# A change to a kernel

A Trainium2 kernel in Tile. Each change is traced through the code before it is run; then its result is given, and at the end why.

## The inputs

From the reference program:

~~~python
D_MODEL = 1024
BATCH = 1
SEQ = 1024
DEPTH = 1
CHUNK = 64
Q_BLOCK = 128
NORM_EPS = 1e-6
GDN_HEADS = 4
GDN_HEAD_DIM = 128
GDN_WIDTH = GDN_HEADS * GDN_HEAD_DIM
CONV_WIDTH = 4
MLA_HEADS = 8
MLA_NOPE_DIM = 64
MLA_ROPE_DIM = 32
MLA_V_DIM = 64
MLA_Q_RANK = 256
MLA_KV_RANK = 128
MLA_WIDTH = MLA_HEADS * MLA_V_DIM
ROPE_THETA = 10000.0
MIX_WIDTH = GDN_WIDTH + MLA_WIDTH
D_FF = 4 * D_MODEL
IN_SIZES = (GDN_WIDTH, GDN_WIDTH, GDN_WIDTH, GDN_WIDTH, GDN_HEADS, GDN_HEADS,
            MLA_Q_RANK, MLA_KV_RANK, MLA_ROPE_DIM)
IN_WIDTH = 4 * GDN_WIDTH + 2 * GDN_HEADS + MLA_Q_RANK + MLA_KV_RANK + MLA_ROPE_DIM
CONV_WIDTH_2 = 512
CONV_GROUPS = 8
CONV_TAPS = 3
N_HEADS = 8
HEAD_DIM = 64
ATTN_WIDTH = N_HEADS * HEAD_DIM
D_FF_2 = 4 * D_MODEL
N_MOD = 6
EPS = 1e-6
IN_COLS = 3 * CONV_WIDTH_2 + 3 * ATTN_WIDTH + 2 * D_MODEL
_drawn_inputs = setup_inputs
def setup_inputs(seed=0):
    out = dict(first_inputs(seed))
    for name, value in second_inputs(seed + 1).items():
        if name != "x":
            out[name + "_2"] = value
    return out
def setup_inputs(seed=0):
    import zlib
    import numpy as np
    out = dict(_drawn_inputs(seed))
    spreads = {}
    factors = {'q_norm': 3.555,
     'b_ada_2': 5.437,
     'g_post_mix_2': 4.236,
     'g_pre_mlp_2': 4.196,
     'g_post_mlp_2': 4.137}
    for name, (base, spread) in spreads.items():
        noise = np.random.default_rng([zlib.crc32(name.encode()), seed]).standard_normal(out[name].shape)
        drawn = base * np.exp(spread * noise) if base else spread * noise
        out[name] = __import__('jax').numpy.asarray(drawn.astype(out[name].dtype))
    for name, factor in factors.items():
        out[name] = (out[name] * factor).astype(out[name].dtype)
    return out
~~~

## The kernel

This version passes the check below. Parts that the changes do not touch are left out, as marked.

~~~python
import numpy as np
from contextlib import ExitStack, contextmanager
import concourse.bass as bass
import concourse.tile as tile
from concourse import mybir
from concourse._compat import with_exitstack
F32 = mybir.dt.float32
F32R = mybir.dt.float32r
I32 = mybir.dt.int32
AF = mybir.ActivationFunctionType
ALU = mybir.AluOpType
AX = mybir.AxisListType
PSUM = bass.MemoryType.PSUM
DRAM = bass.MemoryType.DRAM
P = 128
S = 1024
D = 1024
NT = S // P
KT = D // P
EPS = 1e-6
LEVELS = (1, 2, 4, 8, 16, 32, 64)
C_ID = 0
C_ONE = 128
C_LE = 256
C_GT = 384
C_ST = 512
C_LV = 640
C_FR = C_LV + 128 * len(LEVELS)
C_END = C_FR + 16
R_PRE1, R_FFN1, R_PRE2, R_MLP2 = 0, 8, 16, 24
R_QN, R_KVN, R_CW1, R_CW2, R_C, R_END = 32, 34, 35, 83, 95, 103
def constants():
    i = np.arange(P)
    c = np.zeros((P, C_END), np.float32)
    c[:, C_ID:C_ID + P] = i[:, None] == i[None, :]
    c[:, C_ONE:C_ONE + P] = 1.0
    c[:, C_LE:C_LE + P] = i[:, None] <= i[None, :]
    c[:, C_GT:C_GT + P] = i[:, None] > i[None, :]
    c[:, C_ST:C_ST + P] = i[:, None] < i[None, :]
    for n, s in enumerate(LEVELS):
        j, k = i[:, None], i[None, :]
        c[:, C_LV + n * P:C_LV + (n + 1) * P] = (
            (j // (2 * s) == k // (2 * s)) & (j % (2 * s) < s) & (k % (2 * s) >= s))
    c[:, C_FR:] = np.float32(10000.0) ** (-np.arange(0, 32, 2, dtype=np.float32) / np.float32(32))
    return c
def r32(ap):
    return ap.bitcast(F32)
@with_exitstack
def tile_two_blocks(ctx: ExitStack, tc: tile.TileContext, I, out, stop_at=None, dbg=None):
    nc = tc.nc
    PE, ACT, DVE, POOL, SP = nc.tensor, nc.scalar, nc.vector, nc.gpsimd, nc.sync
    dbg = dbg or {}
    mark = dbg.get("mark", lambda label: None)
    const = ctx.enter_context(tc.tile_pool(name="const", bufs=1))
    sm = ctx.enter_context(tc.tile_pool(name="sm", bufs=4))
    wp = ctx.enter_context(tc.tile_pool(name="wp", bufs=2))
    dr = ctx.enter_context(tc.tile_pool(name="dr", bufs=1, space=DRAM))
    ps = {}
    @contextmanager
    def banks(**sizes):
        with ExitStack() as es:
            for nm, n in sizes.items():
                ps[nm] = es.enter_context(tc.tile_pool(name="ps_" + nm, bufs=n, space=PSUM, reuse_waits="tile"))
            yield
    def sbuf(name, bufs):
        return tc.tile_pool(name=name, bufs=bufs, reuse_waits="tile")
    def interleave(*streams):
        live = [[0.0, n, g, float(total)] for n, (g, total) in enumerate(streams)]
        while live:
            live.sort(key=lambda e: e[:2])
            e = live[0]
            try:
                e[0] += next(e[2]) / e[3]
            except StopIteration:
                live.pop(0)
    def scratch(name, shape):
        return dr.tile(list(shape), F32, name=name)
    x_dr = [scratch(f"xres{i}", (S, D)) for i in range(3)]
    qkv_dr = scratch("qkv_dr", (1536, S))
    gate_dr = scratch("gate_dr", (S, 512))
    mq_dr = [scratch(f"mq{i}", (8, 96, S)) for i in range(2)]
    mk_dr = [scratch(f"mk{i}", (512, S)) for i in range(2)]
    mr_dr = [scratch(f"mr{i}", (32, S)) for i in range(2)]
    mv_dr = [scratch(f"mv{i}", (S, 512)) for i in range(2)]
    sq_dr = [scratch(f"sq{i}", (512, S)) for i in range(2)]
    sk_dr = [scratch(f"sk{i}", (512, S)) for i in range(2)]
    sv_dr = [scratch(f"sv{i}", (S, 512)) for i in range(2)]
    yc_dr = [scratch(f"yc{i}", (512, S)) for i in range(2)]
    so_dr = [scratch(f"so{i}", (512, S)) for i in range(2)]
    sig_dr = scratch("sig", (2 * D, S))
    mod_dr = scratch("mod", (6, D))
    mrg_dr = [scratch(f"mrg{i}", (D, S)) for i in range(2)]
    mix_dr = [scratch(f"mix{i}", (D, S)) for i in range(2)]
    def mm_tile(n=512, name="mm"):
        t = ps["mm"].tile([P, 512], F32, name=name, tag="mm")
        return t[:, :n]
    def tr_tile(name="tr"):
        return ps["tr"].tile([P, 512], F32, name=name, tag="tr")
    def mm3(ps, parts):
        n, last = 0, 3 * len(parts) - 1
        for lh, ll, rh, rl in parts:
            for l, r in ((lh, rh), (lh, rl), (ll, rh)):
                PE.matmul(ps, l, r, start=n == 0, stop=n == last)
                n += 1
    def split(hi, lo, src, scale=None):
        if scale is None:
            ACT.copy(hi, src)
            DVE.tensor_tensor(out=lo, in0=src, in1=r32(hi), op=ALU.subtract)
        else:
            ACT.activation(hi, src, AF.Identity, scale=scale)
            DVE.scalar_tensor_tensor(out=lo, in0=src, scalar=scale, in1=r32(hi), op0=ALU.mult, op1=ALU.subtract)
    def load_w(src, a, n):
        raw = wp.tile([P, 2112], F32, name="w_raw", tag="w_raw", bufs=1)[:, :a * n]
        wh = wp.tile([P, 2112], F32R, name="w_hi", tag="w_hi")[:, :a * n]
        wl = wp.tile([P, 2112], F32R, name="w_lo", tag="w_lo")[:, :a * n]
        v = lambda t: t.rearrange("p (a n) -> p a n", a=a)
        SP.dma_start(v(raw), src)
        split(wh, wl, raw)
        return v(wh), v(wl)
    def w_cols(w, c0, n):
        return load_w(w[:, c0:c0 + n].rearrange("(k p) n -> p k n", p=P), w.shape[0] // P, n)
    def rsqrt(ssq, scale, eps, n=1, name="rs"):
        v = sm.tile([P, n], F32, name=name + "v")
        r = sm.tile([P, n], F32, name=name + "r")
        a = sm.tile([P, n], F32, name=name + "a")
        o = sm.tile([P, n], F32, name=name + "o")
        DVE.tensor_scalar(v, ssq, float(scale), float(eps), ALU.mult, ALU.add)
        ACT.activation(r, v, AF.Ln)
        ACT.activation(r, r, AF.Exp, scale=-0.5)
        DVE.scalar_tensor_tensor(out=a, in0=v, scalar=-0.5, in1=r, op0=ALU.mult, op1=ALU.mult)
        DVE.tensor_tensor(out=a, in0=a, in1=r, op=ALU.mult)
        DVE.scalar_tensor_tensor(out=o, in0=a, scalar=1.5, in1=r, op0=ALU.add, op1=ALU.mult)
        return o
    def log1pexp_nabs(t, src):
        ACT.activation(t, src, AF.Abs)
        ACT.activation(t, t, AF.Exp, scale=-1.0)
        ACT.activation(t, t, AF.Ln, bias=1.0)
    def sigmoid(t, src):
        log1pexp_nabs(t, src)
        DVE.scalar_tensor_tensor(out=t, in0=src, scalar=0.0, in1=t, op0=ALU.min, op1=ALU.subtract)
        ACT.activation(t, t, AF.Exp)
    def bcast_row(dst, vec, n):
        SP.dma_start(dst, vec.rearrange("(o n) -> o n", o=1).broadcast_to([P, n]))
    cst = const.tile([P, C_LE], F32, name="cst")
# ... lines 145 to 147 left out
    vec = const.tile([P, R_END], F32, name="vec")
    def col(r):
        return vec[:, r:r + 1]
    with sbuf("setup", 1) as st, banks(tr=1):
        rows = st.tile([R_END, P], F32, name="rows")
        for r, nm, k in ((R_PRE1, "mix_pre_norm", 8), (R_FFN1, "ffn_pre_norm", 8), (R_PRE2, "g_pre_mix_2", 8),
                         (R_MLP2, "g_pre_mlp_2", 8), (R_QN, "q_norm", 2), (R_KVN, "kv_norm", 1), (R_C, "c_2", 8)):
            SP.dma_start(rows[r:r + k, :], I[nm][0].rearrange("(k p) -> k p", p=P))
        SP.dma_start(rows[R_CW1:R_CW1 + 48, :], I["conv_w"][0].rearrange("t (i p) -> (t i) p", p=P))
        SP.dma_start(rows[R_CW2:R_CW2 + 12, :], I["conv_w_2"][0].rearrange("t (i p) -> (t i) p", p=P))
        pt = tr_tile()
        PE.transpose(pt[:, :R_END], rows, ident[:R_END, :R_END])
        ACT.copy(vec, pt[:, :R_END])
    def norm_to_hT(t, xt, xn, hh, hl, g0, bias=None, tmp_pool=None):
        tok = slice(t * P, (t + 1) * P)
        ssq = sm.tile([P, 1], F32, name="nssq")
        ACT.activation(xn, xt, AF.Square, accum_out=ssq)
        rs = rsqrt(ssq, 1.0 / D, EPS, name="nrs")
        POOL.tensor_scalar(xn, xt, rs, 1.0, ALU.mult, ALU.mult)
        for g in range(2):
            pt = tr_tile()
            for j in range(4):
                PE.transpose(pt[:, j * P:(j + 1) * P], xn[:, (4 * g + j) * P:(4 * g + j + 1) * P], ident)
            if bias is None:
                for j in range(4):
                    k = 4 * g + j
                    split(hh[:, k, tok], hl[:, k, tok], pt[:, j * P:(j + 1) * P], scale=g0[:, k:k + 1])
            else:
                tm = tmp_pool.tile([P, 4, P], F32, name="hmod", bufs=1)
                for j in range(4):
                    k = 4 * g + j
                    ACT.activation(tm[:, j, :], pt[:, j * P:(j + 1) * P], AF.Identity,
                                   scale=g0[:, k:k + 1], bias=bias[:, k:k + 1])
                ks = slice(4 * g, 4 * g + 4)
                POOL.tensor_scalar(hh[:, ks, tok], tm, 1.0, 1.0, ALU.mult, ALU.mult)
                DVE.tensor_tensor(out=hl[:, ks, tok], in0=tm, in1=r32(hh[:, ks, tok]), op=ALU.subtract)
    def new_hT(pool):
        return (pool.tile([P, KT, S], F32R, name="h_hi"), pool.tile([P, KT, S], F32R, name="h_lo"))
    def tok_major(ps, t, h, w):
        tok = slice(t * P, (t + 1) * P)
        mm3(ps, [(h[0][:, k, tok], h[1][:, k, tok], w[0][:, k, :], w[1][:, k, :]) for k in range(w[0].shape[1])])
    def feat_major(ps, c0, sl, h, w):
        mm3(ps, [(w[0][:, k, c0:c0 + P], w[1][:, k, c0:c0 + P], h[0][:, k, sl], h[1][:, k, sl])
                 for k in range(w[0].shape[1])])
    def block1_projections():
        with sbuf("hT1", 1) as hp, sbuf("pa", 2) as pa, sbuf("pa1", 1) as p1, banks(mm=5, tr=3):
            h = new_hT(hp)
            mark("proj.rot")
            fr = p1.tile([P, 16], F32, name="freq")
            SP.dma_start(fr, I["cst"][:, C_FR:C_FR + 16])
            posi = p1.tile([P, NT], I32, name="posi")
            SP.dma_start(posi, I["positions"][0].rearrange("(t p) -> p t", p=P))
            posf = p1.tile([P, NT], F32, name="posf")
            DVE.tensor_copy(posf, posi)
            ang = p1.tile([P, NT, 2, 16], F32, name="ang")
            kk = p1.tile([P, NT, 2, 16], F32, name="angk")
            cs = p1.tile([P, NT, 4, 16], F32, name="cs")
# ... lines 205 to 207 left out
            MAGIC = 12582912.0
            INV2PI = 0.15915494309189535
            DVE.tensor_scalar(kk[:, :, 0, :], ang[:, :, 0, :], INV2PI, 0.25, ALU.mult, ALU.add)
            DVE.tensor_scalar(kk[:, :, 1, :], ang[:, :, 1, :], INV2PI, None, ALU.mult)
            DVE.tensor_scalar(kk, kk, MAGIC, None, ALU.add)
# ... lines 213 to 216 left out
            PIF = 3.1415925
# ... lines 218 to 224 left out
            csF = p1.tile([P, S], F32, name="csF")
# ... lines 226 to 230 left out
            gnorm = p1.tile([P, P], F32, name="gnorm")
            bcast_row(gnorm, I["gdn_out_norm"][0], P)
            dtb = p1.tile([P, 4], F32, name="dtb")
            bcast_row(dtb, I["dt_bias"][0], 4)
            nega = p1.tile([P, 4], F32, name="nega")
# ... lines 236 to 242 left out
            gab = p1.tile([P, NT, 8], F32, name="gab")
            cqT = [p1.tile([P, 2, S], F32R, name=f"cqT{i}") for i in range(2)]
            ckT = [p1.tile([P, S], F32R, name=f"ckT{i}") for i in range(2)]
            def norm_in(t):
                xt = pa.tile([P, D], F32, name="xt")
                SP.dma_start(xt, I["x"][0][t * P:(t + 1) * P, :])
                xn = pa.tile([P, D], F32, name="xn", bufs=1)
                norm_to_hT(t, xt, xn, h[0], h[1], vec[:, R_PRE1:R_PRE1 + 8])
            def low_rank(t):
# ... lines 252 to 256 left out
                junk = pa.tile([P, 256], F32, name="cjunk", bufs=1)
                ssq = sm.tile([P, 2], F32, name="cssq")
# ... lines 259 to 261 left out
                cn = pa.tile([P, 416], F32, name="cqn")
# ... lines 263 to 265 left out
                tk = pa.tile([P, 32], F32, name="krtmp")
# ... lines 267 to 271 left out
            def low_rank_T(t, cn):
# ... lines 273 to 280 left out
                krT = [pa.tile([32, P], F32R, name=f"krT{i}") for i in range(2)]
# ... lines 282 to 293 left out
            za = p1.tile([P, NT, 4], F32, name="za")
            tl = p1.tile([P, NT, 4], F32, name="tl")
# ... lines 296 to 302 left out
            def w_tiles():
                return (wp.tile([P, 2112], F32, name="w_raw", tag="w_raw", bufs=1),
                        wp.tile([P, 2112], F32R, name="w_hi", tag="w_hi"),
                        wp.tile([P, 2112], F32R, name="w_lo", tag="w_lo"))
            def q_up():
# ... lines 308 to 317 left out
                for hd in range(8):
                    for sl in halves:
                        ps = mm_tile()
                        mm3(ps, [(qh[:, k, hd, :], ql[:, k, hd, :], cqT[0][:, k, sl], cqT[1][:, k, sl]) for k in range(2)])
                        oh = pa.tile([P, 512], F32R, name="koh")[:96]
                        ol = pa.tile([P, 512], F32R, name="kol")[:96]
                        split(oh[:64], ol[:64], ps[:64])
                        t1 = pa.tile([P, 512], F32, name="qt1", bufs=1)
                        t2 = pa.tile([P, 512], F32, name="qt2", bufs=1)
# ... lines 327 to 333 left out
            def spill2(dst, rows, cols, ps):
                oh = pa.tile([P, 512], F32R, name="koh")
                ol = pa.tile([P, 512], F32R, name="kol")
                split(oh, ol, ps)
                SP.dma_start(dst[0][rows, cols], r32(oh))
                SP.dma_start(dst[1][rows, cols], r32(ol))
# ... lines 340 to 360 left out
            def gate(c):
                w = w_cols(w_in, 1536 + 256 * c, 256)
                for t in range(NT):
                    ps = mm_tile(256)
                    tok_major(ps, t, h, w)
                    sg = pa.tile([P, 256], F32, name="gsig")
                    sigmoid(sg, ps)
                    DVE.tensor_tensor(out=sg, in0=sg, in1=ps, op=ALU.mult)
                    s3 = sg.rearrange("p (a b) -> p a b", a=2)
                    POOL.tensor_tensor(out=s3, in0=s3, in1=gnorm.unsqueeze(1).to_broadcast([P, 2, P]), op=ALU.mult)
                    SP.dma_start(gate_dr[t * P:(t + 1) * P, c * 256:(c + 1) * 256], sg)
                    yield 2.6
# ... lines 373 to 375 left out
            for sb in (2, 3, 0, 1, 4, 5):
                w = w_cols(w_in, 256 * sb, 256)
                for j in range(2):
                    i = 2 * sb + j
                    xp = pa.tile([P, 3 + S], F32, name="xpad", bufs=1)
# ... lines 381 to 385 left out
                    ac = pa.tile([P, S], F32, name="cacc")
# ... lines 387 to 390 left out
                    tm = pa.tile([P, S], F32, name="ctmp")
# ... lines 392 to 394 left out
    def gdn(gp, g1):
        cm = g1.tile([P, C_FR - C_LE], F32, name="gmask")
        SP.dma_start(cm, I["cst"][:, C_LE:C_FR])
        LE = cm[:, 0:P]
        GT = cm[:, P:2 * P]
        ST = cm[:, 2 * P:3 * P]
        LV = [cm[:, (3 + n) * P:(4 + n) * P] for n in range(len(LEVELS))]
        def s4(v, sl):
            return v[:, sl].unsqueeze(2).to_broadcast([P, sl.stop - sl.start, P])
        def b4(m, sl):
            return m.unsqueeze(1).to_broadcast([P, sl.stop - sl.start, P])
        PAIRS = (slice(0, 2), slice(2, 4))
        ALL = slice(0, 4)
        def tl(name, bufs=1):
            return gp.tile([P, 4, P], F32, name=name, bufs=bufs)
        def pst():
            return ps["g"].tile([P, 4, P], F32, name="gps", tag="g")
        def pairs(mm, ev):
            p = pst()
            for sl in PAIRS:
                for hd in range(sl.start, sl.stop):
                    mm(p[:, hd, :], hd)
                ev(p[:, sl, :], sl)
        def mm(lhs, rhs, ev):
            pairs(lambda o, hd: PE.matmul(o, lhs[:, hd, :], rhs[:, hd, :], start=True, stop=True), ev)
        def tp(src, ev):
            pairs(lambda o, hd: PE.transpose(o, src[:, hd, :], ident), ev)
        def to(dst, eng=ACT):
            if eng is ACT:
                return lambda p, sl: ACT.copy(dst[:, sl, :], p)
            return lambda p, sl: DVE.tensor_copy(dst[:, sl, :], p)
        def times(dst, fac, eng=DVE):
            return lambda p, sl: eng.tensor_tensor(out=dst[:, sl, :], in0=p, in1=fac(sl), op=ALU.mult)
        def minus(dst):
            return lambda p, sl: DVE.tensor_tensor(out=dst[:, sl, :], in0=dst[:, sl, :], in1=p, op=ALU.subtract)
        state = g1.tile([P, 4, P], F32, name="state")
        POOL.memset(state, 0.0)
        qkv_v = qkv_dr.rearrange("(a h d) s -> a d h s", a=3, h=4)
        def chunk(c):
# ... lines 434 to 452 left out
            ex = sm.tile([P, 12], F32, name="gexp")
# ... lines 454 to 483 left out
            PT = tl("g_PT" + pc)
            mm(knT, qT, times(PT, lambda sl: dts[:, sl]))
            yield 0.9
            AT = tl("g_AT" + pc)
            mm(knT, kbT, times(AT, lambda sl: dts[:, sl]))
            yield 0.9
            XT = tl("g_XT" + pc)
# ... lines 491 to 495 left out
            X = tl("g_a" + pc)
            tp(XT, to(X))
            yield 0.3
            for n in range(1, len(LEVELS)):
                As = tl("g_As" + pc, 2)
                POOL.tensor_tensor(out=As, in0=AT, in1=b4(LV[n], ALL), op=ALU.mult)
                Z = tl("g_b" + pc)
# ... lines 503 to 516 left out
            def vnew(o, hd):
                PE.matmul(o, XT[:, hd, :], vb[:, hd, :], start=True, stop=False)
                PE.matmul(o, wT[:, hd, :], state[:, hd, :], start=False, stop=True)
# ... lines 520 to 525 left out
                def upd(p, sl):
                    for hd in range(sl.start, sl.stop):
                        DVE.scalar_tensor_tensor(out=state[:, hd, :], in0=state[:, hd, :], scalar=egl[:, hd:hd + 1],
                                                 in1=p[:, hd - sl.start, :], op0=ALU.mult, op1=ALU.add)
# ... lines 530 to 535 left out
            c1 = sm.tile([P, 4], F32, name="gc1")
# ... lines 537 to 539 left out
            om = sm.tile([P, 4], F32, name="gom")
# ... lines 541 to 548 left out
            mh = gp.tile([P, 4, P], F32R, name="g_mh", bufs=1)
            ml = gp.tile([P, 4, P], F32R, name="g_ml", bufs=1)
# ... lines 551 to 554 left out
        live, nxt, done = [], 0, {}
# ... lines 556 to 567 left out
    def attend(pool, prob, nb, v, vcol, oh, ol):
        po = ps["po"].tile([64, P], F32, name="po", tag="po")
        for g in range(0, nb, 4):
# ... lines 571 to 574 left out
            th = pool.tile([P, 512], F32R, name="pTh")
            tlo = pool.tile([P, 512], F32R, name="pTl")
# ... lines 577 to 584 left out
    def score_tiles(n):
        return [(c0, min(c0 + 512, n), ps["sc"].tile([P, 512], F32, name="sc", tag="sc")) for c0 in range(0, n, 512)]
    def mla(mp):
        scale = float(np.float32(96.0) ** np.float32(-0.5))
        pend = None
        for hd in range(8):
            q = [mp.tile([96, S], F32R, name=f"mq{i}_s") for i in range(2)]
            k = [mp.tile([96, S], F32R, name=f"mk{i}_s") for i in range(2)]
# ... lines 593 to 596 left out
            if hd % 2 == 0:
                v = [mp.tile([P, NT, P], F32R, name=f"mv{i}_s", bufs=1) for i in range(2)]
                for i in range(2):
                    SP.dma_start(r32(v[i]), mv_dr[i][:, hd * 64:(hd + 2) * 64].rearrange("(t p) n -> p t n", p=P))
            for b in range(NT):
                if b % 4 == 0:
                    oh = mp.tile([64, 512], F32R, name="moh", bufs=1)
                    ol = mp.tile([64, 512], F32R, name="mol", bufs=1)
# ... lines 605 to 607 left out
                mx = sm.tile([P, 2], F32, name="mmx")
                sme = sm.tile([P, 2], F32, name="msum")
                p = mp.tile([P, S], F32, name="mp_s")
                for j, (c0, c1, t) in enumerate(sc):
                    mm3(t[:, :c1 - c0], [(q[0][:, qs], q[1][:, qs], k[0][:, c0:c1], k[1][:, c0:c1])])
                    if c1 == n:
                        DVE.memset(t[0:64, c1 - c0 - 64:c1 - c0], -3e38)
                    DVE.tensor_reduce(out=mx[:, j:j + 1], in_=t[:, :c1 - c0], axis=AX.X, op=ALU.max)
                if len(sc) == 2:
                    DVE.tensor_tensor(out=mx[:, 0:1], in0=mx[:, 0:1], in1=mx[:, 1:2], op=ALU.max)
                DVE.tensor_scalar(mx[:, 0:1], mx[:, 0:1], -scale, None, ALU.mult)
                for j, (c0, c1, t) in enumerate(sc):
                    ACT.activation(p[:, c0:c1], t[:, :c1 - c0], AF.Exp, bias=mx[:, 0:1], scale=scale,
                                   accum_out=sme[:, j:j + 1])
                if len(sc) == 2:
                    DVE.tensor_tensor(out=sme[:, 0:1], in0=sme[:, 0:1], in1=sme[:, 1:2], op=ALU.add)
                DVE.reciprocal(sme[:, 0:1], sme[:, 0:1])
                POOL.tensor_scalar(p[:, :n], p[:, :n], sme[:, 0:1], 1.0, ALU.mult, ALU.mult)
                yield 0.16 * (b + 1)
                if pend:
                    yield pend()
                def tail(p=p, b=b, hd=hd, v=v, oh=oh, ol=ol):
                    bb = slice((b % 4) * P, (b % 4 + 1) * P)
                    attend(mp, p, b + 1, v, slice((hd % 2) * 64, (hd % 2) * 64 + 64), oh[:, bb], ol[:, bb])
                    if b % 4 == 3:
                        for i, o in enumerate((oh, ol)):
                            SP.dma_start(mix_dr[i][512 + hd * 64:512 + (hd + 1) * 64, (b // 4) * 512:(b // 4 + 1) * 512], r32(o))
                    return 0.24 * (b + 1)
                pend = tail
        yield pend()
    def epilogue(t, y, gbc, ep, xsrc, xdst, nxt):
        tok = slice(t * P, (t + 1) * P)
        xt = ep.tile([P, D], F32, name="xt")
        SP.dma_start(xt, xsrc[tok, :])
        xn = ep.tile([P, D], F32, name="xn", bufs=1)
        ssq = sm.tile([P, 1], F32, name="essq")
        ACT.activation(xn, y, AF.Square, accum_out=ssq)
        rs = rsqrt(ssq, 1.0 / D, EPS, name="ers")
        DVE.scalar_tensor_tensor(out=y, in0=y, scalar=rs, in1=gbc, op0=ALU.mult, op1=ALU.mult)
        POOL.tensor_tensor(out=xt, in0=xt, in1=y, op=ALU.add)
        SP.dma_start(xdst[tok, :], xt)
        if nxt is not None:
            nxt(t, xt, xn)
    def out_projection(w, src, y, mxp, after):
        for half in range(2):
            ms = []
            for tt in range(4):
                tok = slice((4 * half + tt) * P, (4 * half + tt + 1) * P)
                m = [mxp.tile([P, KT, P], F32R, name=f"mixT{i}") for i in range(2)]
                for i in range(2):
                    SP.dma_start(r32(m[i]), src[i][:, tok].rearrange("(k p) s -> p k s", p=P))
                ms.append(m)
            for c in range(4):
                ws = w_cols(w, 256 * c, 256)
                for tt in range(4):
                    ps = mm_tile(256)
                    tok_major(ps, 0, ms[tt], ws)
                    ACT.copy(y[:, 4 * half + tt, 256 * c:256 * (c + 1)], ps)
            for tt in range(4):
                after(4 * half + tt)
    def ffn(h, w_up, w_dn, y, fp, after, side=lambda c: None):
        NC = w_up.shape[1] // 256
        fs, ws = {}, {}
        def up(c, half):
            sl = slice(half * 512, half * 512 + 512)
            if c not in fs:
                ws[c] = w_cols(w_up, 256 * c, 256)
                fs[c] = [fp.tile([P, 2, S], F32R, name=f"f{i}") for i in range(2)]
            f = fs[c]
            for j in range(2):
                ps = mm_tile()
                feat_major(ps, j * P, sl, h, ws[c])
                r = fp.tile([P, 512], F32, name="f_r", bufs=1)
                ACT.activation(r, ps, AF.Relu)
                ACT.activation(f[0][:, j, sl], r, AF.Square)
                DVE.tensor_tensor(out=r, in0=r, in1=r, op=ALU.mult)
                DVE.tensor_tensor(out=f[1][:, j, sl], in0=r, in1=r32(f[0][:, j, sl]), op=ALU.subtract)
        dws = {}
        def down(c, half):
            if c not in dws:
                dws[c] = load_w(w_dn[256 * c:256 * (c + 1), :].rearrange("(k p) n -> p k n", p=P), 2, D)
            w, f = dws[c], fs[c]
            for t in range(4 * half, 4 * half + 4):
                tok = slice(t * P, (t + 1) * P)
                for n in range(2):
                    ns = slice(512 * n, 512 * n + 512)
                    ps = mm_tile()
                    mm3(ps, [(f[0][:, j, tok], f[1][:, j, tok], w[0][:, j, ns], w[1][:, j, ns]) for j in range(2)])
                    if c == 0:
                        ACT.copy(y[:, t, ns], ps)
                    else:
                        DVE.tensor_tensor(out=y[:, t, ns], in0=y[:, t, ns], in1=ps, op=ALU.add)
        up(0, 0), up(1, 0), up(0, 1), up(1, 1)
        for c in range(NC):
            side(c)
            if c + 2 < NC:
                down(c, 0), down(c, 1)
                up(c + 2, 0), up(c + 2, 1)
        for half in range(2):
            down(NC - 2, half)
            down(NC - 1, half)
            for t in range(4 * half, 4 * half + 4):
                after(t)
    def modulation_piece(i, pool):
        raw = pool.tile([P, KT, P], F32, name="ada_raw")
        SP.dma_start(raw, I["w_ada_2"][0][:, P * i:P * (i + 1)].rearrange("(k p) n -> p k n", p=P))
        acc = pool.tile([P, P], F32, name="ada_acc")
        bro = pool.tile([1, P], F32, name="ada_b", bufs=1)
        SP.dma_start(bro, I["b_ada_2"][0:1, P * i:P * (i + 1)])
        DVE.tensor_scalar(acc, raw[:, 0, :], col(R_C), None, ALU.mult)
        for k in range(1, KT):
            DVE.scalar_tensor_tensor(out=acc, in0=raw[:, k, :], scalar=col(R_C + k), in1=acc, op0=ALU.mult, op1=ALU.add)
        p = mm_tile(P)
        PE.matmul(p[0:1, :], ones[:, 0:1], acc, start=True, stop=True)
        DVE.tensor_tensor(out=bro, in0=bro, in1=p[0:1, :], op=ALU.add)
        SP.dma_start(mod_dr[i // 8:i // 8 + 1, (i % 8) * P:(i % 8) * P + P], bro)
    def modulation_columns(pool):
        rows = pool.tile([48, P], F32, name="mod_rows", bufs=1)
        SP.dma_start(rows, mod_dr.rearrange("m (k p) -> (m k) p", p=P))
        pt = tr_tile()
        PE.transpose(pt[:, :48], rows, ident[:48, :48])
        ACT.copy(mod, pt[:, :48])
        for a, r, m in ((0, R_PRE2, 1), (1, R_MLP2, 4)):
            DVE.scalar_tensor_tensor(out=amod[:, a * 8:a * 8 + 8], in0=mod[:, m * 8:m * 8 + 8], scalar=1.0,
                                     in1=vec[:, r:r + 8], op0=ALU.add, op1=ALU.mult)
    def gated_gain(dst, tmp, m, g):
        bcast_row(dst, mod_dr[m], D)
        bcast_row(tmp, g, D)
        POOL.tensor_tensor(out=dst, in0=dst, in1=tmp, op=ALU.mult)
    halves2 = (slice(0, 512), slice(512, 1024))
    def store2(dst, rows, cols, hi, lo):
        SP.dma_start(dst[0][rows, cols], r32(hi))
        SP.dma_start(dst[1][rows, cols], r32(lo))
    def block2_conv_qkv(h, w_in, pb):
        def slab(c0, fn):
            w = w_cols(w_in, c0, 256)
            for j in range(2):
                for sl in halves2:
                    p = mm_tile()
                    feat_major(p, j * P, sl, h, w)
                    fn(j, sl, p)
        mark("conv2")
        for pr in range(2):
            u = [pb.tile([P, S], F32, name=f"c_u{j}", bufs=1) for j in range(2)]
            v = [pb.tile([P, S + 2], F32, name=f"c_v{j}", bufs=1) for j in range(2)]
            ac = [pb.tile([P, S], F32, name=f"c_a{j}", bufs=1) for j in range(2)]
            slab(1024 + 256 * pr, lambda j, sl, p: ACT.copy(u[j][:, sl], p))
            for j in range(2):
                POOL.memset(v[j][:, 0:2], 0.0)
            slab(512 + 256 * pr, lambda j, sl, p: DVE.tensor_tensor(
                out=v[j][:, 2 + sl.start:2 + sl.stop], in0=u[j][:, sl], in1=p, op=ALU.mult))
            for j in range(2):
                i = 2 * pr + j
                DVE.tensor_scalar(ac[j], v[j][:, 0:S], col(R_CW2 + i), None, ALU.mult)
                for k in range(1, 3):
                    DVE.scalar_tensor_tensor(out=ac[j], in0=v[j][:, k:k + S], scalar=col(R_CW2 + 4 * k + i), in1=ac[j],
                                             op0=ALU.mult, op1=ALU.add)
            def gated(j, sl, p):
                DVE.tensor_tensor(out=ac[j][:, sl], in0=ac[j][:, sl], in1=p, op=ALU.mult)
                oh = pb.tile([P, 512], F32R, name="b_hi")
                ol = pb.tile([P, 512], F32R, name="b_lo")
                split(oh, ol, ac[j][:, sl])
                store2(yc_dr, slice((2 * pr + j) * P, (2 * pr + j + 1) * P), sl, oh, ol)
            slab(256 * pr, gated)
        mark("qkv2")
        for dst, c0, scale in ((sq_dr, 1536, 0.125), (sk_dr, 2048, None)):
            for pr in range(2):
                def qk(j, sl, p):
                    oh = pb.tile([P, 512], F32R, name="b_hi")
                    ol = pb.tile([P, 512], F32R, name="b_lo")
                    split(oh, ol, p, scale=scale)
                    store2(dst, slice((2 * pr + j) * P, (2 * pr + j + 1) * P), sl, oh, ol)
                slab(c0 + 256 * pr, qk)
        for c in range(2):
            w = w_cols(w_in, 2560 + 256 * c, 256)
            for t in range(NT):
                p = mm_tile(256)
                tok_major(p, t, h, w)
                oh = pb.tile([P, 512], F32R, name="b_hi")[:, :256]
                ol = pb.tile([P, 512], F32R, name="b_lo")[:, :256]
                split(oh, ol, p)
                store2(sv_dr, slice(t * P, (t + 1) * P), slice(256 * c, 256 * (c + 1)), oh, ol)
    def gates2(h, w_in, pb):
        for s8 in range(8):
            w = w_cols(w_in, 3072 + 256 * s8, 256)
            for j in range(2):
                for sl in halves2:
                    p = mm_tile()
                    feat_major(p, j * P, sl, h, w)
                    sg = pb.tile([P, 512], F32, name="b_sig")
                    sigmoid(sg, p)
                    r = 256 * s8 + j * P
                    SP.dma_start(sig_dr[r:r + P, sl], sg)
                    yield 5.2
    def stick_breaking(sp):
        one = ones[:, 0:1]
        pend = None
        for hd in range(8):
            rows = slice(hd * 64, (hd + 1) * 64)
            kt = sp.tile([P, S], F32R, name="s_k")
            qh = sp.tile([P, S], F32R, name="s_qh")
            ql = sp.tile([P, S], F32R, name="s_ql")
# ... lines 810 to 814 left out
            if hd % 2 == 0:
                v = [sp.tile([P, NT, P], F32R, name=f"s_v{i}", bufs=1) for i in range(2)]
                for i in range(2):
                    SP.dma_start(r32(v[i]), sv_dr[i][:, hd * 64:(hd + 2) * 64].rearrange("(t p) n -> p t n", p=P))
            for b in range(NT):
                if b % 4 == 0:
                    oh = sp.tile([64, 512], F32R, name="s_oh", bufs=1)
                    ol = sp.tile([64, 512], F32R, name="s_ol", bufs=1)
# ... lines 823 to 825 left out
                t = sp.tile([P, S], F32, name="s_t")
                R = sp.tile([P, S], F32, name="s_R", bufs=3)
# ... lines 828 to 841 left out
                a = sp.tile([P, S], F32, name="s_a")
# ... lines 843 to 850 left out
                def tail(a=a, b=b, hd=hd, v=v, oh=oh, ol=ol):
                    bb = slice((b % 4) * P, (b % 4 + 1) * P)
                    attend(sp, a, b + 1, v, slice((hd % 2) * 64, (hd % 2) * 64 + 64), oh[:, bb], ol[:, bb])
                    if b % 4 == 3:
                        store2(so_dr, slice(hd * 64, (hd + 1) * 64), slice((b // 4) * 512, (b // 4 + 1) * 512), oh, ol)
                    return 0.24 * (b + 1)
                pend = tail
        yield pend()
    def merge(wc, wa, mg):
        yc = [mg.tile([P, 4, S], F32R, name=f"m_yc{i}", bufs=1) for i in range(2)]
        so = [mg.tile([P, 4, S], F32R, name=f"m_so{i}", bufs=1) for i in range(2)]
# ... lines 862 to 865 left out
        for n in range(2):
            w1 = w_cols(wc, 512 * n, 512)
            w2 = w_cols(wa, 512 * n, 512)
            for j in range(4):
                r = 512 * n + j * P
                for sl in halves2:
                    sg = [mg.tile([P, 512], F32, name=f"m_sg{i}") for i in range(2)]
# ... lines 873 to 876 left out
                    DVE.tensor_tensor(out=sg[0], in0=sg[0], in1=p1, op=ALU.mult)
                    p2 = mm_tile()
                    feat_major(p2, j * P, sl, so, w2)
                    DVE.tensor_tensor(out=sg[1], in0=sg[1], in1=p2, op=ALU.mult)
                    POOL.tensor_tensor(out=sg[0], in0=sg[0], in1=sg[1], op=ALU.add)
                    oh = mg.tile([P, 512], F32R, name="m_hi")
                    ol = mg.tile([P, 512], F32R, name="m_lo")
                    split(oh, ol, sg[0])
                    store2(mrg_dr, slice(r, r + P), sl, oh, ol)
    la = const.tile([P, NT, 4], F32, name="la")
    beta = const.tile([P, NT, 4], F32, name="beta")
    mod = const.tile([P, 48], F32, name="mod")
    amod = const.tile([P, 16], F32, name="amod")
    block1_projections()
    with sbuf("g1", 1) as g1, sbuf("gp", 1) as gp, sbuf("mp", 2) as mp, banks(g=3, sc=3, tr=1, po=1):
        mark("gdnmla")
        interleave((gdn(gp, g1), 190), (mla(mp), 116))
    w_in2 = I["w_in_2"][0]
    with sbuf("hT", 1) as hp:
        h = new_hT(hp)
        with banks(mm=6, tr=2):
            with sbuf("yp", 1) as yp, sbuf("ep", 2) as ep:
                y = yp.tile([P, NT, D], F32, name="y")
                gb = ep.tile([P, D], F32, name="gpost", bufs=1)
                bcast_row(gb, I["mix_post_norm"][0], D)
                mark("wout1")
                with sbuf("mx", 4) as mxp:
                    out_projection(I["w_out"][0], mix_dr, y, mxp, lambda t: epilogue(
                        t, y[:, t, :], gb, ep, I["x"][0], x_dr[0],
                        lambda t, xt, xn: norm_to_hT(t, xt, xn, h[0], h[1], vec[:, R_FFN1:R_FFN1 + 8])))
                mark("ffn1")
                with sbuf("fp", 2) as fp:
                    gf = ep.tile([P, D], F32, name="gpost", bufs=1)
                    bcast_row(gf, I["ffn_post_norm"][0], D)
                    def side(c):
                        for i in range(4 * c, 4 * c + 4):
                            if i < 48:
                                modulation_piece(i, fp)
                        if c == 12:
                            modulation_columns(fp)
                    ffn(h, I["w_up"][0], I["w_down"][0], y, fp, lambda t: epilogue(
                        t, y[:, t, :], gf, ep, x_dr[0], x_dr[1],
                        lambda t, xt, xn: norm_to_hT(t, xt, xn, h[0], h[1], amod[:, 0:8], bias=mod[:, 0:8], tmp_pool=ep)),
                        side)
            with sbuf("pb", 2) as pb:
                block2_conv_qkv(h, w_in2, pb)
        with sbuf("pg", 2) as pg, sbuf("sp", 2) as sp, banks(mm=2, sc=4, tr=1, po=1):
            mark("sba")
            interleave((stick_breaking(sp), 100), (gates2(h, w_in2, pg), 166))
    with banks(mm=6, tr=2):
        with sbuf("mg", 2) as mg:
            mark("merge")
            merge(I["w_proj_conv_2"][0], I["w_proj_attn_2"][0], mg)
        with sbuf("hT2", 1) as hp, sbuf("yp2", 1) as yp, sbuf("ep2", 2) as ep:
            h = new_hT(hp)
            y = yp.tile([P, NT, D], F32, name="y")
            gb = ep.tile([P, D], F32, name="gpost", bufs=1)
            gt = ep.tile([P, D], F32, name="xn", bufs=1)
            gated_gain(gb, gt, 2, I["g_post_mix_2"][0])
            mark("wout2")
            with sbuf("mx2", 4) as mxp:
                out_projection(I["w_out_2"][0], mrg_dr, y, mxp, lambda t: epilogue(
                    t, y[:, t, :], gb, ep, x_dr[1], x_dr[2],
                    lambda t, xt, xn: norm_to_hT(t, xt, xn, h[0], h[1], amod[:, 8:16], bias=mod[:, 24:32], tmp_pool=ep)))
            mark("ffn2")
            with sbuf("fp2", 2) as fp:
                gf = ep.tile([P, D], F32, name="gpost", bufs=1)
                gt = ep.tile([P, D], F32, name="xn", bufs=1)
                gated_gain(gf, gt, 5, I["g_post_mlp_2"][0])
                ffn(h, I["w_mlp_in_2"][0], I["w_mlp_out_2"][0], y, fp, lambda t: epilogue(
                    t, y[:, t, :], gf, ep, x_dr[2], out[0], None))
_INS = ["x", "positions", "mix_pre_norm", "w_in", "conv_w", "a_log", "dt_bias", "gdn_out_norm", "q_norm", "w_q_up",
        "kv_norm", "w_kv_up", "w_out", "mix_post_norm", "ffn_pre_norm", "w_up", "w_down", "ffn_post_norm", "c_2",
        "w_ada_2", "b_ada_2", "g_pre_mix_2", "g_post_mix_2", "g_pre_mlp_2", "g_post_mlp_2", "w_in_2", "conv_w_2",
        "w_proj_conv_2", "w_proj_attn_2", "w_out_2", "w_mlp_in_2", "w_mlp_out_2"]
def kernel(**inputs):
    import concourse.bacc as _bacc
    from concourse.bass_utils import run_bass_kernel_spmd as _run
    nc = _bacc.Bacc("TRN2", target_bir_lowering=False, num_devices=1)
    arrays, aps = {}, {}
    for name in _INS:
        a = np.ascontiguousarray(inputs[name])
        arrays[f"in_{name}"] = a
        aps[name] = nc.dram_tensor(f"in_{name}", a.shape, mybir.dt.from_np(a.dtype), kind="ExternalInput").ap()
    arrays["in_cst"] = constants()
    aps["cst"] = nc.dram_tensor("in_cst", arrays["in_cst"].shape, F32, kind="ExternalInput").ap()
    out = nc.dram_tensor("out_0", (1, S, D), F32, kind="ExternalOutput").ap()
    with tile.TileContext(nc) as tc:
        tile_two_blocks(tc, aps, out)
    r = _run(nc, [arrays], core_ids=[0])
    return r.results[0]["out_0"]
~~~

## The check

Each version is built for the chip and then run in the instruction-level simulator with its race detector on. The run must end, and the outputs must be finite and agree with the reference within bounds. A version can fail by a data race, a semaphore race, a deadlock, NaN or inf, wrong values, a read of memory that it has not written, or a refusal by the build. The simulator fills memory that was never written with NaN and refuses most reads of bytes that still belong to an earlier tile. Tile gives a tile its slot at its first write; tiles of one tag take their slots in the order in which the code first writes them, while other ready work may be reordered; a deadlock over slots is found when the kernel is built.

## Change 1, to the kernel above

~~~diff
--- before.py
+++ after.py
@@ -27,6 +27,7 @@
 C_LV = 640
 C_FR = C_LV + 128 * len(LEVELS)
 C_END = C_FR + 16
+FSLOTS = 3
 R_PRE1, R_FFN1, R_PRE2, R_MLP2 = 0, 8, 16, 24
 R_QN, R_KVN, R_CW1, R_CW2, R_C, R_END = 32, 34, 35, 83, 95, 103
 def constants():
@@ -69,6 +70,7 @@
         while live:
             live.sort(key=lambda e: e[:2])
             e = live[0]
+            mark(f"stream{e[1]}")
             try:
                 e[0] += next(e[2]) / e[3]
             except StopIteration:
@@ -89,6 +91,7 @@
     so_dr = [scratch(f"so{i}", (512, S)) for i in range(2)]
     sig_dr = scratch("sig", (2 * D, S))
     mod_dr = scratch("mod", (6, D))
+    mod_raw = scratch("mod_raw", (6, D))
     mrg_dr = [scratch(f"mrg{i}", (D, S)) for i in range(2)]
     mix_dr = [scratch(f"mix{i}", (D, S)) for i in range(2)]
     def mm_tile(n=512, name="mm"):
@@ -173,7 +176,7 @@
                     k = 4 * g + j
                     split(hh[:, k, tok], hl[:, k, tok], pt[:, j * P:(j + 1) * P], scale=g0[:, k:k + 1])
             else:
-                tm = tmp_pool.tile([P, 4, P], F32, name="hmod", bufs=1)
+                tm = tmp_pool.tile([P, 4, P], F32, name="hmod")
                 for j in range(4):
                     k = 4 * g + j
                     ACT.activation(tm[:, j, :], pt[:, j * P:(j + 1) * P], AF.Identity,
@@ -639,7 +642,7 @@
         tok = slice(t * P, (t + 1) * P)
         xt = ep.tile([P, D], F32, name="xt")
         SP.dma_start(xt, xsrc[tok, :])
-        xn = ep.tile([P, D], F32, name="xn", bufs=1)
+        xn = ep.tile([P, D], F32, name="xn")
         ssq = sm.tile([P, 1], F32, name="essq")
         ACT.activation(xn, y, AF.Square, accum_out=ssq)
         rs = rsqrt(ssq, 1.0 / D, EPS, name="ers")
@@ -667,28 +670,26 @@
                 after(4 * half + tt)
     def ffn(h, w_up, w_dn, y, fp, after, side=lambda c: None):
         NC = w_up.shape[1] // 256
-        fs, ws = {}, {}
+        fs, uw, dw = {}, {}, {}
         def up(c, half):
             sl = slice(half * 512, half * 512 + 512)
-            if c not in fs:
-                ws[c] = w_cols(w_up, 256 * c, 256)
-                fs[c] = [fp.tile([P, 2, S], F32R, name=f"f{i}") for i in range(2)]
-            f = fs[c]
+            if c not in uw:
+                uw[c] = w_cols(w_up, 256 * c, 256)
+            f = fs[c, half] = [fp.tile([P, 2, 512], F32R, name=f"f{i}", bufs=FSLOTS) for i in range(2)]
             for j in range(2):
                 ps = mm_tile()
-                feat_major(ps, j * P, sl, h, ws[c])
-                r = fp.tile([P, 512], F32, name="f_r", bufs=1)
+                feat_major(ps, j * P, sl, h, uw[c])
+                r = fp.tile([P, 512], F32, name="f_r")
                 ACT.activation(r, ps, AF.Relu)
-                ACT.activation(f[0][:, j, sl], r, AF.Square)
+                ACT.activation(f[0][:, j], r, AF.Square)
                 DVE.tensor_tensor(out=r, in0=r, in1=r, op=ALU.mult)
-                DVE.tensor_tensor(out=f[1][:, j, sl], in0=r, in1=r32(f[0][:, j, sl]), op=ALU.subtract)
-        dws = {}
+                DVE.tensor_tensor(out=f[1][:, j], in0=r, in1=r32(f[0][:, j]), op=ALU.subtract)
         def down(c, half):
-            if c not in dws:
-                dws[c] = load_w(w_dn[256 * c:256 * (c + 1), :].rearrange("(k p) n -> p k n", p=P), 2, D)
-            w, f = dws[c], fs[c]
-            for t in range(4 * half, 4 * half + 4):
-                tok = slice(t * P, (t + 1) * P)
+            if c not in dw:
+                dw[c] = load_w(w_dn[256 * c:256 * (c + 1), :].rearrange("(k p) n -> p k n", p=P), 2, D)
+            w, f = dw[c], fs.pop((c, half))
+            for tt in range(4):
+                t, tok = 4 * half + tt, slice(tt * P, (tt + 1) * P)
                 for n in range(2):
                     ns = slice(512 * n, 512 * n + 512)
                     ps = mm_tile()
@@ -697,33 +698,41 @@
                         ACT.copy(y[:, t, ns], ps)
                     else:
                         DVE.tensor_tensor(out=y[:, t, ns], in0=y[:, t, ns], in1=ps, op=ALU.add)
-        up(0, 0), up(1, 0), up(0, 1), up(1, 1)
-        for c in range(NC):
-            side(c)
-            if c + 2 < NC:
-                down(c, 0), down(c, 1)
-                up(c + 2, 0), up(c + 2, 1)
-        for half in range(2):
-            down(NC - 2, half)
-            down(NC - 1, half)
-            for t in range(4 * half, 4 * half + 4):
-                after(t)
-    def modulation_piece(i, pool):
-        raw = pool.tile([P, KT, P], F32, name="ada_raw")
-        SP.dma_start(raw, I["w_ada_2"][0][:, P * i:P * (i + 1)].rearrange("(k p) n -> p k n", p=P))
-        acc = pool.tile([P, P], F32, name="ada_acc")
-        bro = pool.tile([1, P], F32, name="ada_b", bufs=1)
-        SP.dma_start(bro, I["b_ada_2"][0:1, P * i:P * (i + 1)])
-        DVE.tensor_scalar(acc, raw[:, 0, :], col(R_C), None, ALU.mult)
-        for k in range(1, KT):
-            DVE.scalar_tensor_tensor(out=acc, in0=raw[:, k, :], scalar=col(R_C + k), in1=acc, op0=ALU.mult, op1=ALU.add)
-        p = mm_tile(P)
+        up(0, 0), up(1, 0), up(0, 1), down(0, 0), up(1, 1), down(0, 1)
+        for c in range(2, NC - 1):
+            side(c - 2)
+            up(c, 0), down(c - 1, 0), up(c, 1), down(c - 1, 1)
+        c = NC - 1
+        up(c, 0), down(c - 1, 0), down(c, 0)
+        for t in range(4):
+            after(t)
+        up(c, 1), down(c - 1, 1), down(c, 1)
+        for t in range(4, 8):
+            after(t)
+    def modulation_acc(i, pool):
+        acc = pool.tile([P, 512], F32, name="ada_acc")
+        for q in range(4):
+            raw = pool.tile([P, KT, P], F32, name="ada_raw")
+            c0 = 512 * i + P * q
+            SP.dma_start(raw, I["w_ada_2"][0][:, c0:c0 + P].rearrange("(k p) n -> p k n", p=P))
+            a = acc[:, P * q:P * (q + 1)]
+            DVE.tensor_scalar(a, raw[:, 0, :], col(R_C), None, ALU.mult)
+            for k in range(1, KT):
+                DVE.scalar_tensor_tensor(out=a, in0=raw[:, k, :], scalar=col(R_C + k), in1=a, op0=ALU.mult, op1=ALU.add)
+        return acc
+    def modulation_sum(i, acc, pool):
+        row = pool.tile([P, 512], F32, name="f_r")[0:1, :]
+        p = mm_tile()
         PE.matmul(p[0:1, :], ones[:, 0:1], acc, start=True, stop=True)
-        DVE.tensor_tensor(out=bro, in0=bro, in1=p[0:1, :], op=ALU.add)
-        SP.dma_start(mod_dr[i // 8:i // 8 + 1, (i % 8) * P:(i % 8) * P + P], bro)
+        ACT.copy(row, p[0:1, :])
+        SP.dma_start(mod_raw[i // 2:i // 2 + 1, (i % 2) * 512:(i % 2) * 512 + 512], row)
     def modulation_columns(pool):
-        rows = pool.tile([48, P], F32, name="mod_rows", bufs=1)
-        SP.dma_start(rows, mod_dr.rearrange("m (k p) -> (m k) p", p=P))
+        both = pool.tile([P, 512], F32, name="ada_acc")
+        rows, bro = both[:48, 0:P], both[:48, P:2 * P]
+        SP.dma_start(rows, mod_raw.rearrange("m (k p) -> (m k) p", p=P))
+        SP.dma_start(bro, I["b_ada_2"][0].rearrange("(k p) -> k p", p=P))
+        DVE.tensor_tensor(out=rows, in0=rows, in1=bro, op=ALU.add)
+        SP.dma_start(mod_dr.rearrange("m (k p) -> (m k) p", p=P), rows)
         pt = tr_tile()
         PE.transpose(pt[:, :48], rows, ident[:48, :48])
         ACT.copy(mod, pt[:, :48])
@@ -739,23 +748,27 @@
         SP.dma_start(dst[0][rows, cols], r32(hi))
         SP.dma_start(dst[1][rows, cols], r32(lo))
     def block2_conv_qkv(h, w_in, pb):
+        def part(w, sl, fn):
+            for j in range(2):
+                p = mm_tile()
+                feat_major(p, j * P, sl, h, w)
+                fn(j, sl, p)
         def slab(c0, fn):
             w = w_cols(w_in, c0, 256)
-            for j in range(2):
-                for sl in halves2:
-                    p = mm_tile()
-                    feat_major(p, j * P, sl, h, w)
-                    fn(j, sl, p)
+            for sl in halves2:
+                part(w, sl, fn)
         mark("conv2")
         for pr in range(2):
             u = [pb.tile([P, S], F32, name=f"c_u{j}", bufs=1) for j in range(2)]
             v = [pb.tile([P, S + 2], F32, name=f"c_v{j}", bufs=1) for j in range(2)]
             ac = [pb.tile([P, S], F32, name=f"c_a{j}", bufs=1) for j in range(2)]
-            slab(1024 + 256 * pr, lambda j, sl, p: ACT.copy(u[j][:, sl], p))
             for j in range(2):
                 POOL.memset(v[j][:, 0:2], 0.0)
-            slab(512 + 256 * pr, lambda j, sl, p: DVE.tensor_tensor(
-                out=v[j][:, 2 + sl.start:2 + sl.stop], in0=u[j][:, sl], in1=p, op=ALU.mult))
+            wu, wc = w_cols(w_in, 1024 + 256 * pr, 256), w_cols(w_in, 512 + 256 * pr, 256)
+            for sl in halves2:
+                part(wu, sl, lambda j, sl, p: ACT.copy(u[j][:, sl], p))
+                part(wc, sl, lambda j, sl, p: DVE.tensor_tensor(
+                    out=v[j][:, 2 + sl.start:2 + sl.stop], in0=u[j][:, sl], in1=p, op=ALU.mult))
             for j in range(2):
                 i = 2 * pr + j
                 DVE.tensor_scalar(ac[j], v[j][:, 0:S], col(R_CW2 + i), None, ALU.mult)
@@ -908,10 +921,12 @@
                 with sbuf("fp", 2) as fp:
                     gf = ep.tile([P, D], F32, name="gpost", bufs=1)
                     bcast_row(gf, I["ffn_post_norm"][0], D)
+                    pend = {}
                     def side(c):
-                        for i in range(4 * c, 4 * c + 4):
-                            if i < 48:
-                                modulation_piece(i, fp)
+                        if c < 12:
+                            pend[c] = modulation_acc(c, fp)
+                        if c - 1 in pend:
+                            modulation_sum(c - 1, pend.pop(c - 1), fp)
                         if c == 12:
                             modulation_columns(fp)
                     ffn(h, I["w_up"][0], I["w_down"][0], y, fp, lambda t: epilogue(
@@ -931,7 +946,7 @@
             h = new_hT(hp)
             y = yp.tile([P, NT, D], F32, name="y")
             gb = ep.tile([P, D], F32, name="gpost", bufs=1)
-            gt = ep.tile([P, D], F32, name="xn", bufs=1)
+            gt = ep.tile([P, D], F32, name="xn")
             gated_gain(gb, gt, 2, I["g_post_mix_2"][0])
             mark("wout2")
             with sbuf("mx2", 4) as mxp:
@@ -941,7 +956,7 @@
             mark("ffn2")
             with sbuf("fp2", 2) as fp:
                 gf = ep.tile([P, D], F32, name="gpost", bufs=1)
-                gt = ep.tile([P, D], F32, name="xn", bufs=1)
+                gt = ep.tile([P, D], F32, name="xn")
                 gated_gain(gf, gt, 5, I["g_post_mlp_2"][0])
                 ffn(h, I["w_mlp_in_2"][0], I["w_mlp_out_2"][0], y, fp, lambda t: epilogue(
                     t, y[:, t, :], gf, ep, x_dr[2], out[0], None))
@@ -961,7 +976,7 @@
     arrays["in_cst"] = constants()
     aps["cst"] = nc.dram_tensor("in_cst", arrays["in_cst"].shape, F32, kind="ExternalInput").ap()
     out = nc.dram_tensor("out_0", (1, S, D), F32, kind="ExternalOutput").ap()
-    with tile.TileContext(nc) as tc:
+    with tile.TileContext(nc, schedule_with_timeline_sim=True) as tc:
         tile_two_blocks(tc, aps, out)
     r = _run(nc, [arrays], core_ids=[0])
     return r.results[0]["out_0"]
~~~

### Trace

1. The diff, in order.
 - `FSLOTS = 3`: slots for tags `f0`, `f1`.
 - `interleave`: a `mark` call, by default a lambda that returns None.
 - `mod_raw`: a new DRAM scratch of shape (6, 1024).
 - `hmod` and the epilogue's `xn` lose `bufs=1` and take the default 2 of `ep`.
 - `ffn`: f tiles become half tiles [P,2,512], `f_r` has 2 slots, the order of `up`/`down` is new, and weights are held in `uw` and `dw`.
 - modulation: 12 accumulators [P,512], a one-row matmul into an `mm` bank, `mod_raw` rows, and the bias added in `modulation_columns`.
 - `block2_conv_qkv`: `part`, with two weights loaded before the halves loop.
 - `side`: a `pend` dictionary. `gt` tiles: `xn` with 2 slots.
 - `schedule_with_timeline_sim=True`: a scheduling option.

2. `mod_raw`: who writes it before it is read? `modulation_sum(i)` writes `mod_raw[i // 2, (i % 2) * 512 : +512]`. i=0 fills row 0 columns 0..511, i=5 row 2 columns 512..1023, i=11 row 5 columns 512..1023. All 6144 values are covered if i runs 0..11. `side` is called as `side(c - 2)` for c=2..14, that is 0..12. `side(0)` makes acc 0, `side(1)` makes acc 1 and sums 0, `side(11)` makes acc 11 and sums 10, and `side(12)` sums 11 and then calls `modulation_columns`. The read of `mod_raw` follows all twelve writes in code, and Tile tracks the dependency.

3. Modulation operands. `p[0:1, :]` is 512 fp32, one 2 KiB bank, with `start=True, stop=True`. `ACT.copy(row, p[0:1, :])` reads PSUM on an engine allowed to. `row` is partition 0 of an `f_r` tile. Only that row is written, and only that row goes out by DMA. `both[:48, 0:P]` and `both[:48, P:2*P]` are each filled by a DMA before the add. `b_ada_2[0]` viewed as (48, 128) matches the row-major view of `mod_raw`: row 8m+k is vector m, piece k. `mod_dr` gets biased rows, as `gated_gain` needs. Values hold.

4. `ada_acc` slots: 2. In `side(1)`, acc 1 takes the second slot while acc 0 waits for its sum. `side(2)` needs acc 0 released, and sum 0 came in `side(1)`. At `side(12)` sum 11 precedes `both`. Closed by the order inside `side`.

5. f slots, three each. `up(0,0)` takes 0, `up(1,0)` 1, `up(0,1)` 2, and `down(0,0)` frees 0. `up(1,1)` takes 0, and `down(0,1)` frees 2. For c=2: `up(2,0)` takes 2, `down(1,0)` frees 1, `up(2,1)` takes 1, and `down(1,1)` frees 0. At most three are live. At the end, `up(15,0)` makes (14,0), (14,1), (15,0) three; two are freed before `up(15,1)`. The count fits. Token index `tt * P` inside the half tile matches the columns written there.

6. Weight slots. `load_w` allocates `w_hi` and `w_lo` from `wp`, whose `bufs=2`; `w_raw` has one slot, released by the split.
 - Start: uw0, uw1 fill both. dw0, third, comes in `down(0,0)`, after `up(0,1)`, the last reader of uw0.
 - c=2: uw2 follows `up(1,1)`, which ended uw1. dw1 follows `down(0,1)`, which ended dw0.
 - c=8: live before it are uw7 and dw6, both finished. uw8 and dw7 take the two slots.
 - c=14 ends with uw14 and dw13 finished.

7. The tail, c=15 (`NC` = 4096 / 256 = 16). `up(c, 0)` loads uw15. `down(c - 1, 0)` loads dw14. Both slots are now held. Then `down(c, 0)` finds 15 not in `dw` and loads dw15, a third pair. Is either earlier weight finished? uw15 is read again by `up(c, 1)`, since `feat_major(ps, j * P, sl, h, uw[c])` runs for both halves. dw14 is read again by `down(c - 1, 1)`. Both readers stand after `down(c, 0)` in the code. So three weights are needed with two slots.

8. Can the scheduler save this by running `up(15,1)` first? It needs no new weight, and its f slot is available once `down(14,0)` frees one. But its matmuls first write `mm` tiles, and tiles of one tag are first written in code order. The eight `mm` tiles of `down(15,0)` come before those of `up(15,1)`, and their first write is a matmul reading dw15. The chain is: dw15 waits for the release of uw15 or dw14; uw15 waits for `up(15,1)`; its `mm` tiles wait for those of `down(15,0)`; those wait for dw15. The dw14 branch passes through `down(14,1)`, whose `mm` tiles are later still. The cycle closes on either branch, whatever the six banks hold. In the old tail, `down(NC-2, half)` and `down(NC-1, half)` needed only dw14 and dw15, with every up weight finished, so two slots sufficed.

9. Convolution part: `wu` and `wc` are two live weights, both finished before `slab(256 * pr, gated)` loads a third. Before them the last weights are finished. `v[j][:, 0:2]` is zeroed, and `u[j][:, sl]` is written by `part(wu, ...)` before `part(wc, ...)` reads the same half. This place holds.

10. `after(t)` for t=0..3 now precedes `up(15,1)`. In block 1's ffn it overwrites h tokens 0..511, while `up(15,1)` reads 512..1023. y rows 0..3 are complete after `down(15,0)`. `amod` is ready from `side(12)`. No value fault.

11. Space in the first ffn, bytes per partition: `wp` 5 × 8448 = 42240, h 65536, y 32768, `ep` 8192+8192+4096+4096 = 24576, `fp` 24576+4096+8192+4096 = 40960, `const` 1024+412+128+128+192+64 = 1948. The sum is 208028. Against about 208 KiB that leaves about 4,800 for `sm`, some of whose tags are in left-out lines. Compared with before, `ep` grew by 6144, and `fp` went from 45056 (with padding of the small row tiles) to 40960, a net growth of about 2 KiB. `sm` tiles, at four slots of roughly 32 bytes, take 128 bytes per tag, so about 38 tags fit. The printed lines show some 16, so a refusal is possible but not indicated.

12. Weighing: values, `mod_raw`, f slots and the convolution all hold. Space is tight and unsettled. The weight slots in the ffn tail form a cycle on every schedule that respects first-write order, with `w_hi` and `w_lo` each needing three slots out of two. The forecast is a deadlock over slots, found when the kernel is built, first at `down(15, 0)` of block 1's ffn.

Verdict before the run: it deadlocks (chance of passing: 4 in 100).

### Result

The version deadlocked.

~~~text
DeadlockException: Deadlock detected!
Tile xt_15031 (needed by I-15032, InstDMACopy from kernel.py::644) is waiting for a slot of tag 'xt' (without tag= or offset=, a tile's tag is its name) of pool 'ep' (bufs=2); all of that tag's slots are held by xt_14921, xt_14976.
Tile w_raw_15565 (needed by I-15568, InstDMACopy from kernel.py::120) is waiting for a slot of tag 'w_raw' (without tag= or offset=, a tile's tag is its name) of pool 'wp' (bufs=1); all of that tag's slots are held by w_raw_14851.
Tile w_hi_14852 (needed by I-14855, InstTensorCopy from kernel.py::110) is waiting for a slot of tag 'w_hi' (without tag= or offset=, a tile's tag is its name) of pool 'wp' (bufs=2); all of that tag's slots are held by w_hi_14714, w_hi_14782.
If the tiles on a line above must be live at the same time, raise bufs= for their tag or give some of them another tag.
  line 979, in kernel: with tile.TileContext(nc, schedule_with_timeline_sim=True) as tc:
~~~

## Trying a fix

Step 7 found this. `w_hi_14852` is the high half of dw15, refused while `w_hi_14714` (uw15) and `w_hi_14782` (dw14) hold both slots. `w_raw_15565` waits behind its raw copy `w_raw_14851`. `xt_15031` waits behind `xt_14921` and `xt_14976`, whose epilogues need `down(15, 0)`.

~~~diff
--- before.py
+++ after.py
@@ -704,8 +704,9 @@
             up(c, 0), down(c - 1, 0), up(c, 1), down(c - 1, 1)
         c = NC - 1
-        up(c, 0), down(c - 1, 0), down(c, 0)
+        up(c, 0), down(c - 1, 0), up(c, 1), down(c - 1, 1)
+        down(c, 0)
         for t in range(4):
             after(t)
-        up(c, 1), down(c - 1, 1), down(c, 1)
+        down(c, 1)
         for t in range(4, 8):
             after(t)
~~~

Now uw15 and dw14 both have their last readers before dw15 is loaded, so two slots serve. The f count stays at three: `down(14, 0)` frees one before `up(15, 1)`. Both ffn calls share this tail, and `after(t)` for the first half still precedes `down(15, 1)`. The patch adds no tile. What remains is the chance of a fault that the deadlock hid. Chance of passing: 88 in 100.

The patched version passed the check.

The run confirms that the new tail removes the deadlock over slots and that nothing else fails this check; the patched version was not run on a chip. The patch cures the fault and keeps the change. It gives up the place of the first four `after(t)` ahead of `up(c, 1)` and `down(c - 1, 1)`. By slot count, moving `down(c - 1, 1)` was not needed. Both `ffn` calls share the tail, and the printed code shows no second place to mend.

## Why change 1 failed

Two rules decide. Tiles of one tag are first written in code order, as the check's description states, and a slot is free only after its tile's last use. The two slots of `w_hi` and `w_lo` come from the code. Before the change the old start and loop had issued every `up` before the tail, so its two `down` weights had both slots to themselves.

On a chip. The build stops while the instructions are being ordered, so no program exists and nothing reaches a chip.

The trace in hindsight. Steps 7 and 8 decided it, and both hold: the first counts the live weight pairs, and the second closes the escape through an earlier `up(15,1)` by the order of the `mm` tiles. The message names no `mm` tile, so that link rests on the stated rule. Step 11's terms add up to its 208028 bytes, but `vec`'s 412 bytes are padded to 416, so the total over the printed tiles is 208032 and about 4,800 bytes remain of about 212,800; its allowance for `sm` was an estimate over left-out lines. The patched version keeps every one of those tiles and passed, so the space doubt is settled as no refusal. The same pass bears out, for this check, the half f tiles, the `mod_raw` route, `ada_acc` with two slots and the reordered convolution loads, though none of them was tested alone.

To carry over. When a software-pipelined loop shares one weight tag between two kinds of load, count the live weights in the peeled last trip separately: each weight stays live until its second half has read it, and a shared PSUM tag can stop that reader from moving ahead of the load that waits.
